# A change to a kernel

A Trainium2 kernel in Tile. Each change is traced through the code before it is run; then its result is given, and at the end why.

## The inputs

From the reference program:

~~~python
D_MODEL = 1024
BATCH = 1
SEQ = 256
DEPTH = 2
D_MIX = D_MODEL
N_ATTN_HEADS = 8
HEAD_DIM = 64
D_ATTN = N_ATTN_HEADS * HEAD_DIM
D_LRU = D_MIX - D_ATTN
N_LRU_BLOCKS = 8
LRU_BLOCK = D_LRU // N_LRU_BLOCKS
CONV_WIDTH = 4
LRU_C = 8.0
DILATED_PATTERNS = ((128, 1), (512, 4), (2048, 16))
N_BUCKETS = 32
MAX_DISTANCE = 2048
D_IN = 3 * D_ATTN + 2 * D_LRU
D_FF_DENSE = 2816
N_EXPERTS = 8
TOP_K = 2
D_FF_EXPERT = 3584
N_DENSE = (DEPTH + 1) // 2
N_MOE = DEPTH // 2
DEEPNORM_ALPHA = (2.0 * DEPTH) ** 0.25
DEEPNORM_BETA = (8.0 * DEPTH) ** -0.25
LN_EPS = 1e-5
RMS_EPS = 1e-6
NEG_INF = -1e30
kernel_name = 'hybrid_rglru_dilated_attn_moe'
f32 = jnp.float32
_drawn_inputs = setup_inputs
def setup_inputs(seed: int = 0) -> dict:
    key = jax.random.key(seed)
    ks = jax.random.split(key, 24)
    nrm = lambda k, shape, scale: jax.random.normal(k, shape, f32) * scale
    a0 = jax.random.uniform(ks[9], (DEPTH, D_LRU), f32, minval=0.9, maxval=0.999)
    s0 = a0 ** (1.0 / LRU_C)
    return {
        'x': nrm(ks[0], (BATCH, SEQ, D_MODEL), 1.0),
        'w_in': nrm(ks[1], (DEPTH, D_MODEL, D_IN), D_MODEL ** -0.5),
        'conv_w': nrm(ks[2], (DEPTH, CONV_WIDTH, 1, D_LRU), CONV_WIDTH ** -0.5),
        'conv_b': nrm(ks[3], (DEPTH, D_LRU), 0.01),
        'w_a': nrm(ks[4], (DEPTH, N_LRU_BLOCKS, LRU_BLOCK, LRU_BLOCK), LRU_BLOCK ** -0.5),
        'b_a': nrm(ks[5], (DEPTH, D_LRU), 0.01),
        'w_x': nrm(ks[6], (DEPTH, N_LRU_BLOCKS, LRU_BLOCK, LRU_BLOCK), LRU_BLOCK ** -0.5),
        'b_x': nrm(ks[7], (DEPTH, D_LRU), 0.01),
        'lru_lambda': jnp.log(s0) - jnp.log1p(-s0),
        'rel_bias': nrm(ks[8], (N_BUCKETS, N_ATTN_HEADS), 0.5),
        'g_attn': 1.0 + nrm(ks[10], (DEPTH, D_ATTN), 0.02),
        'g_lru': 1.0 + nrm(ks[11], (DEPTH, D_LRU), 0.02),
        'w_out': nrm(ks[12], (DEPTH, D_MIX, D_MODEL), D_MIX ** -0.5 * DEEPNORM_BETA),
        'ln1_g': 1.0 + nrm(ks[13], (DEPTH, D_MODEL), 0.02),
        'ln1_b': nrm(ks[14], (DEPTH, D_MODEL), 0.01),
        'ln2_g': 1.0 + nrm(ks[15], (DEPTH, D_MODEL), 0.02),
        'ln2_b': nrm(ks[16], (DEPTH, D_MODEL), 0.01),
        'ffn_w_gate': nrm(ks[17], (N_DENSE, D_MODEL, D_FF_DENSE), D_MODEL ** -0.5),
        'ffn_w_up': nrm(ks[18], (N_DENSE, D_MODEL, D_FF_DENSE), D_MODEL ** -0.5),
        'ffn_w_down': nrm(ks[19], (N_DENSE, D_FF_DENSE, D_MODEL), D_FF_DENSE ** -0.5 * DEEPNORM_BETA),
        'router_w': nrm(ks[20], (N_MOE, D_MODEL, N_EXPERTS), D_MODEL ** -0.5),
        'moe_w_gate': nrm(ks[21], (N_MOE, N_EXPERTS, D_MODEL, D_FF_EXPERT), D_MODEL ** -0.5),
        'moe_w_up': nrm(ks[22], (N_MOE, N_EXPERTS, D_MODEL, D_FF_EXPERT), D_MODEL ** -0.5),
        'moe_w_down': nrm(ks[23], (N_MOE, N_EXPERTS, D_FF_EXPERT, D_MODEL), D_FF_EXPERT ** -0.5 * DEEPNORM_BETA),
    }
def setup_inputs(seed=0):
    import zlib
    import numpy as np
    out = dict(_drawn_inputs(seed))
    spreads = {}
    factors = {'b_a': 22.949, 'b_x': 8.0, 'g_attn': 6.386, 'g_lru': 11.953}
    for name, (base, spread) in spreads.items():
        noise = np.random.default_rng([zlib.crc32(name.encode()), seed]).standard_normal(out[name].shape)
        drawn = base * np.exp(spread * noise) if base else spread * noise
        out[name] = __import__('jax').numpy.asarray(drawn.astype(out[name].dtype))
    for name, factor in factors.items():
        out[name] = (out[name] * factor).astype(out[name].dtype)
    return out
~~~

## The kernel

This version passes the check below. Parts that the changes do not touch are left out, as marked.

~~~python
import math
from contextlib import ExitStack
import concourse.bass as bass
import concourse.tile as tile
from concourse import mybir
from concourse.bass import ds
from concourse._compat import with_exitstack
F32 = mybir.dt.float32
F32R = mybir.dt.float32r
I32 = mybir.dt.int32
AF = mybir.ActivationFunctionType
ALU = mybir.AluOpType
AX = mybir.AxisListType
P = 128
D = 1024
S = 256
H = 8
DA = 512
DIN = 2560
FD = 2816
FE = 3584
E = 8
DEPTH = 2
ALPHA = (2.0 * DEPTH) ** 0.25
LN_EPS = 1e-5
RMS_EPS = 1e-6
GELU_C = math.sqrt(2.0 / math.pi)
KC = D // P
UNSEL = 1024.0
NHI = 4
NM4 = 11
NM2 = 8
NW_BASE = 3
NW_MX = 3
NW_EXTRA = 7
LOOK = 2
class WeightStream:
    def __init__(self, tc, pool, units):
        self.nc = tc.nc
        self.units = units
        self.loaded = 0
        self.n_hi = 0
        self.n_lo = 0
        self.taken = 0
        self.w = {}
        self.hl = {}
        self.owner = {}
        self.free = [(pool, f"w{j}") for j in range(NW_BASE)]
        self.ring = {p: [(pool, f"{p}{j}") for j in range(NHI)] for p in ("hi", "lo")}
        self.first = None
    def add_ring(self, pool, n):
        self.free += [(pool, f"w{j}") for j in range(n)]
        self._fill()
    def shrink_lo(self):
        self.free.append(self.ring["lo"].pop(0))
        self._fill()
    def _tile(self, slot, i, kind, dt):
        return slot[0].tile([P, 2048], dt, name=f"{kind}{i}", tag=slot[1])
    def _split_tile(self, i, kind):
        slot = self.ring[kind].pop(0)
        self.ring[kind].append(slot)
        return self._tile(slot, i, kind, F32R)
    def _fill(self):
        while self.free and self.loaded < len(self.units):
            self._load()
    def _load(self):
        i = self.loaded
        src, dims, scale = self.units[i]
        self.owner[i] = self.free.pop(0)
        w = self._tile(self.owner[i], i, "w", F32)
        v = w.rearrange("p (k n) -> p k n", k=dims[0])
        if i == 0:
            n = dims[0] // 2
            for j in range(2):
                a = slice(j * n, (j + 1) * n)
                self.nc.sync.dma_start(v[:, a, :], src[:, a, :])
                self.first[0](j + 1)
        else:
            self.nc.sync.dma_start(v, src)
        self.w[i] = w
        self.loaded += 1
    def _parts(self, i):
        scale = self.units[i][2]
        m = 2 if i == 0 or scale is not None else 1
        n = 2048 // m
        return [(slice(j * n, (j + 1) * n), scale[j] if scale is not None else None) for j in range(m)]
    def _hi(self):
        i = self.n_hi
        while self.loaded <= i:
            self._load()
        w = self.w[i]
        hi = self._split_tile(i, "hi")
        for a, sc in self._parts(i):
            if sc is None:
                self.nc.scalar.activation(hi[:, a], w[:, a], AF.Copy)
            else:
                self.nc.scalar.activation(hi[:, a], w[:, a], AF.Copy, scale=sc)
            if i == 0:
                self.first[1](0)
        self.hl[i] = [hi]
        self.n_hi += 1
    def _lo(self, engine=None):
        i = self.n_lo
        while self.n_hi <= i:
            self._hi()
        V = engine or self.nc.vector
        w = self.w.pop(i)
        hi = self.hl[i][0]
        lo = self._split_tile(i, "lo")
        for a, sc in self._parts(i):
            if sc is None:
                V.tensor_tensor(out=lo[:, a], in0=w[:, a], in1=hi[:, a].bitcast(F32), op=ALU.subtract)
            else:
                V.scalar_tensor_tensor(lo[:, a], w[:, a], sc, hi[:, a].bitcast(F32),
                                       op0=ALU.mult, op1=ALU.subtract)
            if i == 0:
                self.first[1](1)
        self.hl[i].append(lo)
        self.n_lo += 1
        self.free.append(self.owner.pop(i))
        self._fill()
    def ahead_hi(self, n=LOOK):
        while self.n_hi < min(len(self.units), self.taken + n):
            self._hi()
    def ahead(self, n=LOOK):
        while self.n_lo < min(len(self.units), self.taken + n):
            self._lo()
    def next(self, look=LOOK):
        i = self.taken
        while self.n_lo <= i:
            self._lo()
        self.taken += 1
        self.ahead(look)
        hi, lo = self.hl.pop(i)
        k = self.units[i][1][0]
        return (hi.rearrange("p (k n) -> p k n", k=k), lo.rearrange("p (k n) -> p k n", k=k))
@with_exitstack
def trunk(ctx, tc, x, xT, w_in, w_out, prm, wbd, rb, ohc, cst, ln1_g, ln1_b, ln2_g, ln2_b,
          ffn_w_gate, ffn_w_up, ffn_w_down, router_w, moe_w_gate, moe_w_up, moe_w_down, out):
    nc = tc.nc
    V, A, T, G = nc.vector, nc.scalar, nc.tensor, nc.gpsimd
    base = ctx.enter_context(tc.tile_pool(name="base", bufs=1))
    ps = ctx.enter_context(tc.tile_pool(name="ps", bufs=1, space=bass.MemoryType.PSUM))
    dram = ctx.enter_context(tc.tile_pool(name="dram", bufs=1, space=bass.MemoryType.DRAM))
    ctx.enter_context(tc.manual_schedule())
    cnt = [0]
    def sm(shape=None):
        cnt[0] += 1
        t = ps.tile([P, 512], F32, name=f"sm{cnt[0]}", tag="sm", bufs=4)
        if shape:
            t = t.rearrange("p (a b) -> p a b", a=shape)
        return t
    bank_pool = [None, None]
    def banks():
        if bank_pool[0] is not None:
            bank_pool[0].close()
        cnt[0] += 1
        bank_pool[0] = ExitStack()
        bank_pool[1] = bank_pool[0].enter_context(
            tc.tile_pool(name=f"banks{cnt[0]}", bufs=1, space=bass.MemoryType.PSUM, reuse_waits="tile"))
    def halves():
        cnt[0] += 1
        return [bank_pool[1].tile([P, 512], F32, name=f"acc{cnt[0]}_{i}", tag="acc", bufs=4) for i in range(2)]
    def big(shape=None):
        cnt[0] += 1
        t = bank_pool[1].tile([P, 1024], F32, name=f"big{cnt[0]}", tag="big", bufs=2)
        if shape:
            t = t.rearrange("p (a b) -> p a b", a=shape)
        return t
    def mm(o, l, r, first, last):
        T.matmul(o, l, r, start=first, stop=last)
    units = []
    TS = [slice(0, P), slice(P, S)]
    HS = [slice(0, 512), slice(512, 1024)]
    def kblk(w, c0, n):
        return w[:, c0:c0 + n].rearrange("(k p) e -> p k e", p=P)
    def rblk(w, r0, n):
        return w[r0:r0 + n * P, :].rearrange("(k p) e -> p k e", p=P)
    def prm_col(L, i, c):
        j = L * 72 + i * 4 + c
        return prms[:, j:j + 1]
    def ln_col(L, which, gb, k):
        j = L * 72 + 40 + which * 16 + gb * 8 + k
        return prms[:, j:j + 1]
    def mixer_units(L):
        w = w_in[L]
        for c0 in (1536, 1792, 0, 256, 512, 768, 2048, 2304):
            units.append((kblk(w, c0, 256), (8, 256), None))
        for kh in range(2):
            units.append((w[kh * 512:(kh + 1) * 512, 1024:1536].rearrange("(k p) e -> p k e", p=P), (4, 512), None))
        for c in (4, 6, 0, 2):
            sc = [prm_col(L, 8 + (c + j) // 4, (c + j) % 4) for j in range(2)]
            units.append((rblk(w_out[L], c * P, 2), (2, 1024), sc))
    NB = FE // 512
    blocks = [(e, b) for e in range(E) for b in range(NB)]
# ... lines 196 to 204 left out
        def gu_src(w, e, b, kh):
            return w[0, e, kh * 512:(kh + 1) * 512, b * 512:(b + 1) * 512].rearrange("(k p) f -> p k f", p=P)
# ... lines 207 to 216 left out
    wpool = ctx.enter_context(tc.tile_pool(name="wpool", bufs=1))
    lnp = ctx.enter_context(tc.tile_pool(name="lnp", bufs=1))
    rt = ctx.enter_context(tc.tile_pool(name="rt", bufs=1))
    mx_stack = ExitStack()
    lnq = mx_stack.enter_context(tc.tile_pool(name="lnq", bufs=1))
    prms = lnq.tile([P, 144], F32, name="prms")
    all_units()
    U = WeightStream(tc, wpool, units)
    mxs = ExitStack()
    mxp = mxs.enter_context(tc.tile_pool(name="mxp", bufs=1, side="right"))
    xh = mxp.tile([P, KC, S], F32R, name="xh")
    xl = mxp.tile([P, KC, S], F32R, name="xl")
    ax = base.tile([P, 2, D], F32, name="ax")
    csts = base.tile([P, 384], F32, name="csts")
# ... lines 231 to 233 left out
    tri = mxp.tile([P, P], F32, name="tri")
    trir = base.tile([P, P], F32R, name="trir")
    onesr = base.tile([P, P], F32R, name="onesr")
    ones = base.tile([P, 2], F32, name="ones")
    mhalf = base.tile([P, 1], F32, name="mhalf")
# ... lines 239 to 241 left out
    bias_t = mxp.tile([P, H, S], F32, name="bias_t")
    rw = lnq.tile([P, KC, E], F32, name="rw")
    def row_bcast(v):
        return bass.AP(tensor=v.tensor, offset=v.offset, ap=[[0, P], [1, D]])
    def ln_params(g, b, L):
        tg = lnq.tile([P, D], F32, name=f"lng{cnt[0]}", tag="lng")
        tb = lnq.tile([P, D], F32, name=f"lnb{cnt[0]}", tag="lnb")
        cnt[0] += 1
        nc.sync.dma_start(tg, row_bcast(g[L]))
        nc.sync.dma_start(tb, row_bcast(b[L]))
        return tg, tb
    def rsqrt(o, ms, eps, scale):
        V.tensor_scalar(o, ms, scale, eps, op0=ALU.mult, op1=ALU.add)
        G.tensor_tensor(out=o, in0=o, in1=mhalf, op=ALU.pow)
    class LayerNorm:
        def __init__(self, r, gb, o):
            self.r, self.gb, self.o = r, gb, o
            self.st = lnp.tile([P, 2, 6], F32, name=f"st{cnt[0]}", tag="st", bufs=2)
            self.mv = lnp.tile([P, 2], F32, name=f"mv{cnt[0]}", tag="mv", bufs=2)
            cnt[0] += 1
        def stats(self, hf):
            V.bn_stats(self.st[:, hf, :], self.r[:, HS[hf]])
        def apply(self):
            r, mv = self.r, self.mv
            V.bn_aggr(mv, self.st)
            rsqrt(mv[:, 1:2], mv[:, 1:2], LN_EPS, 1.0)
            for n in HS:
                V.scalar_tensor_tensor(r[:, n], r[:, n], mv[:, 0:1], self.gb[0][:, n],
                                       op0=ALU.subtract, op1=ALU.mult)
            for n in HS:
                V.scalar_tensor_tensor(self.o[:, n], r[:, n], mv[:, 1:2], self.gb[1][:, n],
                                       op0=ALU.mult, op1=ALU.add)
    def transpose_x(y, q, emit):
        p = sm(4)
        for j in range(4):
            k = q * 4 + j
            T.transpose(p[:, j, :], y[:, k * P:(k + 1) * P], ident)
        emit(slice(q * 4, q * 4 + 4), p)
    def run(mms, between={}):
        for i, m in enumerate(mms):
            if i in between:
                between[i]()
            mm(*m)
    xt = [rt.tile([P, D], F32, name=f"xt{t}") for t in range(2)]
    nsp8 = base.tile([P, 2, 4], F32, name="nsp8")
    setup = ExitStack()
    sp_ = setup.enter_context(tc.tile_pool(name="setup", bufs=1, side="right"))
    xTs = sp_.tile([P, KC, S], F32, name="xTs")
    rbs = mxp.tile([33, H], F32, name="rbs")
    ohs = mxp.tile([33, 384], F32, name="ohs")
    vb = mxp.tile([H, 384], F32, name="vb")
    ev = base.tile([P, 2, 4], F32, name="ev")
    zv = base.tile([P, 2, 4], F32, name="zv")
    z2 = base.tile([P, 2, 4], F32, name="z2")
    sr = base.tile([P, 2, 4], F32, name="sr")
    def x_load(j):
        if j < 2:
            a = slice(j * 4, j * 4 + 4)
            nc.sync.dma_start(xTs[:, a, :], xT[:, a, :])
    xs = [0, 0]
    def x_split(part):
        j = xs[part]
        xs[part] += 1
        if j < 2:
            a = slice(j * 4, j * 4 + 4)
            if part == 0:
                A.activation(xh[:, a, :], xTs[:, a, :], AF.Copy)
            else:
                V.tensor_tensor(out=xl[:, a, :], in0=xTs[:, a, :], in1=xh[:, a, :].bitcast(F32), op=ALU.subtract)
    U.first = (x_load, x_split)
# ... lines 312 to 325 left out
        V.tensor_tensor(out=ev, in0=ev, in1=lam, op=ALU.max)
        A.activation(ev, ev, AF.Exp, scale=-1.0)
        V.tensor_scalar(zv, ev, 2.0, None, op0=ALU.add)
        V.reciprocal(z2, zv)
        V.tensor_tensor(out=zv, in0=ev, in1=z2, op=ALU.mult)
        V.tensor_tensor(out=z2, in0=zv, in1=zv, op=ALU.mult)
# ... lines 332 to 335 left out
        V.tensor_tensor(out=sr, in0=sr, in1=zv, op=ALU.mult)
        V.tensor_scalar(ev, lam, -1.0, 0.0, op0=ALU.mult, op1=ALU.max)
        V.tensor_scalar(sr, sr, 2.0, None, op0=ALU.mult)
        V.tensor_tensor(out=sr, in0=sr, in1=ev, op=ALU.add)
        V.tensor_scalar(nsp8, sr, -8.0, None, op0=ALU.mult)
    def bias_setup():
# ... lines 342 to 345 left out
        vd = dram.tile([H, 384], F32, name="vd")
        vr = dram.tile([P, H, 384], F32, name="vr")
# ... lines 348 to 353 left out
    def proj_unit(p, w, o):
        wh, wl = w
        for c in range(2):
            cs = slice(c * P, (c + 1) * P)
            for k in range(KC):
                mm(p[:, c, o], wh[:, k, cs], xh[:, k, o], k == 0, False)
                mm(p[:, c, o], wh[:, k, cs], xl[:, k, o], False, False)
                mm(p[:, c, o], wl[:, k, cs], xh[:, k, o], False, k == KC - 1)
    def project():
        p = sm(2)
        proj_unit(p, U.next(), slice(0, S))
        return p
    def first_projects(prev):
# ... lines 367 to 383 left out
        return res
    def transpose_pair(src):
        p = sm(2)
        for c in range(2):
            for t in range(2):
                T.transpose(p[:, c, TS[t]], src(t, c), ident)
        return p
    def down_mm(acc, first, last, lh, ll, wh, wl):
        for hf in range(2):
            mm(acc[hf], lh, wh[:, HS[hf]], first, False)
            mm(acc[hf], lh, wl[:, HS[hf]], False, False)
        for hf in range(2):
            mm(acc[hf], ll, wh[:, HS[hf]], False, last)
    def mixer(L, pool, prev):
        def mt(shape, name, dt=F32):
            n = math.prod(shape[1:])
            tag = {1024: "m4", 512: "m2"}.get(n, name)
            return pool.tile(shape, dt, name=f"{name}_{L}", tag=tag, bufs={"m4": NM4, "m2": NM2}.get(tag, 1))
# ... lines 402 to 406 left out
        def conv(j, p):
            for c in range(2):
                cc = 2 * j + c
                A.activation(uc[:, cc, :], p[:, c, :], AF.Identity, scale=prm_col(L, 3, cc), bias=prm_col(L, 4, cc))
                for w, sh in ((2, 1), (1, 2), (0, 3)):
                    V.scalar_tensor_tensor(uc[:, cc, sh:], p[:, c, :S - sh], prm_col(L, w, cc), uc[:, cc, sh:],
                                           op0=ALU.mult, op1=ALU.add)
        def project_to(dst, j, scale):
            p = project()
            A.activation(dst[:, 2 * j:2 * j + 2, :], p, AF.Copy, scale=scale)
# ... lines 417 to 448 left out
        V.tensor_tensor(out=rg, in0=av, in1=av, op=ALU.mult)
        V.scalar_tensor_tensor(th, rg, 1.0, th, op0=ALU.add, op1=ALU.mult)
        V.tensor_tensor(out=ig, in0=ig, in1=uc, op=ALU.mult)
        project_to(kT, 1, 1.0)
        A.activation(th, th, AF.Sqrt, scale=-0.25)
        V.tensor_tensor(out=ig, in0=ig, in1=th, op=ALU.mult)
# ... lines 455 to 458 left out
        def project_gate(j):
            p = project()
            o = slice(2 * j, 2 * j + 2)
            A.activation(gt[:, o, :], p, AF.Copy)
            A.activation(tg[:, o, :], p, AF.Square)
        project_gate(0)
# ... lines 465 to 467 left out
        Z = mt([P, 2, H], "Z")
        sc = []
        for par in range(2):
            pr = slice(par * 64, par * 64 + 64)
            s0 = sm(4)
            s1 = big(4)
            for c in range(4):
                mm(s0[:, c, :], qT[pr, c, 0:P], kT[pr, c, 0:P], True, True)
            for c in range(4):
                mm(s1[:, c, :], qT[pr, c, P:S], kT[pr, c, :], True, True)
            sc.append((s0, s1))
        def exps(par):
            for t, Pt in enumerate((P0[par], P1[par])):
                for c in range(4):
                    h = 2 * c + par
                    A.activation(Pt[:, c, :], Pt[:, c, :], AF.Exp, bias=mx[:, t, par, c:c + 1],
                                 accum_out=Z[:, t, h:h + 1])
        for par in range(2):
            s0, s1 = sc[par]
            hs = slice(par * 4, par * 4 + 4)
            V.tensor_tensor(out=P0[par], in0=s0, in1=bias_t[:, hs, P:S], op=ALU.add)
            V.tensor_reduce(out=mx[:, 0, par, :], in_=P0[par], op=ALU.max, axis=AX.X, negate=True)
# ... lines 490 to 497 left out
        V.tensor_scalar(tg, tg, 0.044715, 1.0, op0=ALU.mult, op1=ALU.add)
        V.tensor_tensor(out=tg, in0=tg, in1=gt, op=ALU.mult)
        A.activation(tg, tg, AF.Tanh, scale=GELU_C)
        V.scalar_tensor_tensor(gt, tg, 1.0, gt, op0=ALU.add, op1=ALU.mult)
        V.tensor_tensor(out=gt, in0=gt, in1=uc, op=ALU.mult)
        for kh in range(2):
            wh, wl = U.next(2 - kh)
            for t in range(2):
                for k in range(4):
                    kk = kh * 4 + k
                    mm(pv[t], xh[:, kk, TS[t]], wh[:, k, :], kk == 0, False)
                    mm(pv[t], xh[:, kk, TS[t]], wl[:, k, :], False, False)
                    mm(pv[t], xl[:, kk, TS[t]], wh[:, k, :], False, kk == KC - 1)
        for t in range(2):
            A.activation(vt[:, t, :], pv[t], AF.Copy)
        if L == DEPTH - 1:
            mxs.close()
            U.add_ring(moe_stack.enter_context(tc.tile_pool(name="wr", bufs=1, side="right",
                                                            reuse_waits="tile")), NW_MX)
        Lh = mt([P, 4, S], "Lh", F32R)
        Ll = mt([P, 4, S], "Ll", F32R)
        rl = mt([P, 2], "rl")
        ra = mt([P, 2], "ra")
        PTa = [mt([P, 2, 4, P], f"PTa{par}") for par in range(2)]
        PTb = [mt([P, 4, P], f"PTb{par}") for par in range(2)]
        A.activation(Lh, gt, AF.Copy)
        V.tensor_tensor(out=Ll, in0=gt, in1=Lh.bitcast(F32), op=ALU.subtract)
        for par in range(2):
            pa = big(8)
# ... lines 527 to 531 left out
            for c in range(4):
                T.transpose(pb[:, c, :], P1[par][:, c, P:S], ident)
            A.activation(PTa[par].rearrange("p j c q -> p (j c) q"), pa, AF.Copy)
            V.tensor_copy(PTb[par], pb)
        A.activation(tg, gt, AF.Square)
        V.reciprocal(Z, Z)
        r = [ax[:, t, :] for t in range(2)]
        pl = [None, None]
        def out_l(u):
            wh, wl = U.next(2)
            for t in range(2):
                if u == 0:
                    pl[t] = big(2)
                p = pl[t]
                for j in range(2):
                    c = 2 * u + j
                    down_mm((p[:, 0, :], p[:, 1, :]), c == 0, c == 3, Lh[:, c, TS[t]], Ll[:, c, TS[t]],
                            wh[:, j, :], wl[:, j, :])
        def out_r(t):
            V.scalar_tensor_tensor(r[t], pl[t].rearrange("p a b -> p (a b)"), rl[:, t:t + 1], r[t],
                                   op0=ALU.mult, op1=ALU.add)
        if L == 0:
            V.tensor_scalar(ax, ax, ALPHA, None, op0=ALU.mult)
        U.ahead(2)
        out_l(0)
# ... lines 557 to 565 left out
        O = mt([P, 2, H, 64], "O")
# ... lines 567 to 595 left out
        def mms(t, hf):
            p = pas[t][hf] = sm()
            n = HS[hf]
            m = []
            for c in range(4):
                wh, wl = wA[c // 2]
                m.append((p, Ah[:, c, TS[t]], wh[:, c % 2, n], c == 0, False))
                m.append((p, Ah[:, c, TS[t]], wl[:, c % 2, n], False, False))
            for c in range(4):
                m.append((p, Al[:, c, TS[t]], wA[c // 2][0][:, c % 2, n], False, c == 3))
            return m
        def add(t, hf):
            n = HS[hf]
            V.scalar_tensor_tensor(r[t][:, n], pas[t][hf], ra[:, t:t + 1], r[t][:, n], op0=ALU.mult, op1=ALU.add)
        return mms, add, gb
    def dense(pool, prev):
        nfp = FD // 256
        def split(src):
            hhl = pool.tile([P, 2, 2, S], F32R, name=f"hhl{cnt[0]}", tag="m4", bufs=NM4)
            cnt[0] += 1
            A.activation(hhl[:, 0], src, AF.Copy)
            V.tensor_tensor(out=hhl[:, 1], in0=src, in1=hhl[:, 0].bitcast(F32), op=ALU.subtract)
            return hhl
        def glu(pg, pu):
            sg = pool.tile([P, 2, S], F32, name=f"sg{cnt[0]}", tag="m2", bufs=NM2)
            A.activation(sg, pg, AF.Silu)
            V.tensor_tensor(out=sg, in0=sg, in1=pu, op=ALU.mult)
            return split(sg)
        def down(fp, t, w, hhl):
            for j in range(2):
                down_mm(acc[t], fp == 0 and j == 0, fp == nfp - 1 and j == 1,
                        hhl[:, 0, j, TS[t]], hhl[:, 1, j, TS[t]], w[0][:, j, :], w[1][:, j, :])
        px = first_projects(prev)
        banks()
        gb = ln_params(ln2_g, ln2_b, 0)
        acc = [halves(), halves()]
        sg = pool.tile([P, 2, S], F32, name="sgx", tag="m2", bufs=NM2)
        for t in range(2):
            A.activation(sg[:, t, :], px[t][:, 0, :], AF.Silu)
            V.tensor_tensor(out=sg[:, t, :], in0=sg[:, t, :], in1=px[t][:, 1, :], op=ALU.mult)
        for fp in range(1, nfp):
            pg = project()
            if fp == 1:
                hprev = split(transpose_pair(lambda t, c: sg[:, t, c * P:(c + 1) * P]))
            pu = project()
            if fp == nfp - 1:
                U.ahead(3)
            hcur = glu(pg, pu)
            if fp < nfp - 1:
                w = U.next()
                for t in range(2):
                    down(fp - 1, t, w, hprev)
            hprev, hold = hcur, hprev
        U._lo(G)
        w = [U.next(1), U.next(0)]
        hh = [hold, hprev]
        def mms(t, hf):
            n = HS[hf]
            m = []
            for c in range(4):
                h, (wh, wl) = hh[c // 2], w[c // 2]
                m.append((acc[t][hf], h[:, 0, c % 2, TS[t]], wh[:, c % 2, n], False, False))
                m.append((acc[t][hf], h[:, 0, c % 2, TS[t]], wl[:, c % 2, n], False, False))
                m.append((acc[t][hf], h[:, 1, c % 2, TS[t]], wh[:, c % 2, n], False, c == 3))
            return m
        def add(t, hf):
            n = HS[hf]
            V.tensor_tensor(out=ax[:, t, n], in0=ax[:, t, n], in1=acc[t][hf], op=ALU.add)
        return mms, add, gb
    setup.close()
    moe_stack = ExitStack()
    mpool = mx_stack.enter_context(tc.tile_pool(name="mpool", bufs=1))
    def x_emit(t):
        def emit(a, p):
            h = xh[:, a, TS[t]]
            A.activation(h, p, AF.Copy)
            V.tensor_tensor(out=xl[:, a, TS[t]], in0=p, in1=h.bitcast(F32), op=ALU.subtract)
        return emit
    def scaled(t):
        A.activation(ax[:, t, :], xt[t], AF.Copy, scale=ALPHA)
    def boundary(f):
        mms, add, gb = f
        ln = [LayerNorm(ax[:, t, :], gb, xt[t]) for t in range(2)]
        for hf in range(2):
            run(mms(0, hf))
            add(0, hf)
            ln[0].stats(hf)
        ln[0].apply()
        run(mms(1, 0))
        add(1, 0)
        ln[1].stats(0)
        run(mms(1, 1), {8: lambda: transpose_x(xt[0], 0, x_emit(0)), 11: lambda: transpose_x(xt[0], 1, x_emit(0))})
        U.ahead_hi(3)
        scaled(0)
        add(1, 1)
        ln[1].stats(1)
        ln[1].apply()
        def rest():
            U.ahead(2)
            scaled(1)
        return [lambda: transpose_x(xt[1], 0, x_emit(1)), lambda: transpose_x(xt[1], 1, x_emit(1)), rest]
    f = mixer(0, mpool, None)
    f = dense(mpool, f)
    f = mixer(1, mpool, f)
    xf = [mpool.tile([P, 4, S], F32, name=f"xf{q}", tag="m4", bufs=NM4) for q in range(2)]
    def xf_emit(t):
        def emit(a, p):
            A.activation(xf[a.start // 4][:, :, TS[t]], p, AF.Copy)
        return emit
    mms, add, gb = f
    ln = [LayerNorm(ax[:, t, :], gb, xt[t]) for t in range(2)]
    for t in range(2):
        for hf in range(2):
            run(mms(t, hf))
            add(t, hf)
            ln[t].stats(hf)
        ln[t].apply()
    plg = sm()
    for t in range(2):
        for q in range(2):
            transpose_x(xt[t], q, xf_emit(t))
        for k in range(KC):
            mm(plg[:, t * E:(t + 1) * E], xf[k // 4][:, k % 4, TS[t]], rw[:, k, :], k == 0, k == KC - 1)
        scaled(t)
        if t == 0:
            U._hi()
    U.ahead_hi(4)
    mx_stack.close()
    banks()
    ep = moe_stack.enter_context(tc.tile_pool(name="ep", bufs=1, reuse_waits="tile"))
    wx = moe_stack.enter_context(tc.tile_pool(name="wx", bufs=1, side="right", reuse_waits="tile"))
    U.add_ring(wx, NW_EXTRA)
    for i in range(2):
        U._lo(G)
    lg = rt.tile([P, 2, E], F32, name="lg")
    cmp = ep.tile([P, 2, E, 2, E], F32, name="cmp", tag="oht")
    rank = rt.tile([P, 2, E], F32, name="rank")
    sel = rt.tile([P, 2, E], F32R, name="sel")
    pr = rt.tile([P, 2, E], F32, name="pr")
    pos = rt.tile([P, 2, E], F32, name="pos")
    mxl = rt.tile([P, 2], F32, name="mxl")
    zs = rt.tile([P, 2], F32, name="zs")
    cntf = rt.tile([P, 1], F32, name="cntf")
    cnti = rt.tile([1, 1], I32, name="cnti")
# ... lines 740 to 742 left out
    V.tensor_tensor(out=cmp[:, :, :, 0, :], in0=lj, in1=le, op=ALU.is_equal)
    V.tensor_tensor(out=cmp[:, :, :, 0, :], in0=cmp[:, :, :, 0, :], in1=jmask, op=ALU.mult)
    V.tensor_tensor(out=cmp[:, :, :, 1, :], in0=lj, in1=le, op=ALU.is_gt)
    V.tensor_reduce(out=rank, in_=cmp.rearrange("p t e a j -> p t e (a j)"), op=ALU.add, axis=AX.X)
    V.tensor_scalar(sel, rank, 1.5, None, op0=ALU.is_lt)
# ... lines 748 to 752 left out
    def one_hot(pool, posc, name):
        oh = pool.tile([P, 2, P], F32, name=name, tag="oh")
        for t in range(2):
            V.tensor_scalar(oh[:, t, :], iota, posc(t), None, op0=ALU.is_equal)
        return oh
    def gather(oh, dst):
        for q in range(2):
            p = sm(4)
            for j in range(4):
                k = q * 4 + j
                for t in range(2):
                    mm(p[:, j, :], xt[t][:, k * P:(k + 1) * P], oh[:, t, :], t == 0, t == 1)
            dst(q, p)
    def transposed_one_hot(pool, oh, name):
        p = sm()
        for t in range(2):
            T.transpose(p[:, t * P:(t + 1) * P], oh[:, t, :], ident)
        oht = pool.tile([P, 2, P], F32R, name=name, tag="oht")
        V.tensor_copy(oht, p[:, 0:2 * P].rearrange("p (t n) -> p t n", t=2))
        return oht
    def y_split(pool, a, name):
        y = [pool.tile([P, 512], F32R, name=f"{name}{i}", tag=f"y{i}") for i in range(2)]
        A.activation(y[0], a, AF.Copy)
        V.tensor_tensor(out=y[1], in0=a, in1=y[0].bitcast(F32), op=ALU.subtract)
        return y
    def combine(oht, y, hf, prc):
        for t in range(2):
            p = sm()
            mm(p, oht[:, t, :], y[0], True, False)
            mm(p, oht[:, t, :], y[1], False, True)
            V.scalar_tensor_tensor(ax[:, t, HS[hf]], p, prc(t), ax[:, t, HS[hf]], op0=ALU.mult, op1=ALU.add)
    st = {}
    ohe = {}
    def expert_one_hot(e):
        ohe[e] = one_hot(ep, lambda t: pos[:, t, e:e + 1], f"oh{e}")
    def start_expert(e):
        gh = ep.tile([P, KC, P], F32R, name=f"gh{e}", tag="gh")
        gl = ep.tile([P, KC, P], F32R, name=f"gl{e}", tag="gl")
        def dst(q, p):
            a = slice(q * 4, q * 4 + 4)
            A.activation(gh[:, a, :], p, AF.Copy)
            V.tensor_tensor(out=gl[:, a, :], in0=p, in1=gh[:, a, :].bitcast(F32), op=ALU.subtract)
        gather(ohe[e], dst)
        st[e] = (gh, gl)
    def moe_project(gh, gl, between=None):
        p = sm()
        for kh in range(2):
            wh, wl = U.next()
            if kh == 1 and between is not None:
                between()
            for k in range(4):
                kk = kh * 4 + k
                mm(p, gh[:, kk, :], wh[:, k, :], kk == 0, False)
                mm(p, gh[:, kk, :], wl[:, k, :], False, False)
                mm(p, gl[:, kk, :], wh[:, k, :], False, kk == KC - 1)
        return p
    acc = {}
    def transpose_block(e, b, h):
        p = sm(4)
        for j in range(4):
            T.transpose(p[:, j, :], h[:, j * P:(j + 1) * P], ident)
        hh = ep.tile([P, 4, P], F32R, name=f"hh{e}_{b}", tag="hh")
        hl = ep.tile([P, 4, P], F32R, name=f"hl{e}_{b}", tag="hl")
        A.activation(hh, p, AF.Copy)
        V.tensor_tensor(out=hl, in0=p, in1=hh.bitcast(F32), op=ALU.subtract)
        return hh, hl
    def down_block(e, b, h, hh, hl):
        if b == 0:
            acc[e] = halves()
        a = acc[e]
        for u in range(2):
            wh, wl = U.next()
            for j in range(2):
                c = u * 2 + j
                first = b == 0 and c == 0
                last = b == NB - 1 and c == 3
                for hf in range(2):
                    n = slice(hf * 512, (hf + 1) * 512)
                    mm(a[hf], hh[:, c, :], wh[:, j, n], first, False)
                    mm(a[hf], hh[:, c, :], wl[:, j, n], False, False)
                for hf in range(2):
                    n = slice(hf * 512, (hf + 1) * 512)
                    mm(a[hf], hl[:, c, :], wh[:, j, n], False, last)
    def finish_expert(e):
        oht = transposed_one_hot(ep, ohe[e], f"oht{e}")
        for hf in range(2):
            y = y_split(ep, acc[e][hf], f"y{e}_{hf}_")
            yield
            combine(oht, y, hf, lambda t: pr[:, t, e:e + 1])
    expert_one_hot(0)
    V.tensor_reduce(out=mxl, in_=lg, op=ALU.max, axis=AX.X, negate=True)
    for t in range(2):
        A.activation(pr[:, t, :], lg[:, t, :], AF.Exp, bias=mxl[:, t:t + 1])
    A.activation(zs, mxl, AF.Silu)
    U.ahead(4)
# ... lines 848 to 851 left out
    V.tensor_reduce(out=cntf, in_=pc[:, 0:E], op=ALU.max, axis=AX.X)
    V.tensor_copy(cnti, cntf[0:1, 0:1])
    V.tensor_tensor(out=pr, in0=pr, in1=selv, op=ALU.mult)
    V.tensor_reduce(out=zs, in_=pr, op=ALU.add, axis=AX.X)
    V.reciprocal(zs, zs)
    V.tensor_tensor(out=pr, in0=pr, in1=zs[:, :, None].to_broadcast([P, 2, E]), op=ALU.mult)
    pend = None
    for e, b in blocks:
        gh, gl = st[e]
        hhl = []
        pg = moe_project(gh, gl, None if pend is None else lambda: hhl.extend(transpose_block(*pend)))
        h = ep.tile([P, 512], F32, name=f"h{e}_{b}", tag="h")
        A.activation(h, pg, AF.Silu)
        if b == 1 and e > 0:
            next(fin)
        pu = moe_project(gh, gl)
        V.tensor_tensor(out=h, in0=h, in1=pu, op=ALU.mult)
        if b == NB - 1 and e + 1 < E:
            start_expert(e + 1)
            expert_one_hot(e)
        if pend is not None:
            down_block(*pend, *hhl)
            if b == 1 and e > 0:
                next(fin, None)
            if b == 0:
                fin = finish_expert(e - 1)
                next(fin)
        if b == 2:
            expert_one_hot(min(e + 1, E - 1))
        pend = (e, b, h)
    down_block(*pend, *transpose_block(*pend))
    gbt = wpool.tile([P, 2, D], F32, name="gb2", tag="w0")
    nc.sync.dma_start(gbt[:, 0, :], row_bcast(ln2_g[1]))
    nc.sync.dma_start(gbt[:, 1, :], row_bcast(ln2_b[1]))
    gb2 = (gbt[:, 0, :], gbt[:, 1, :])
    for _ in finish_expert(E - 1):
        pass
    moe_stack.close()
    mc = nc.values_load(cnti[0:1, 0:1], min_val=0, max_val=S)
    with tc.If(mc > P):
        with tc.For_i(0, E, 1) as e:
            with tc.tile_pool(name="ov", bufs=1) as ov, tc.tile_pool(name="ow", bufs=2) as ow:
                pc = ov.tile([P, 2], F32, name="pc")
                wc = ov.tile([P, 2], F32, name="wc")
                for src, dst in ((pos, pc), (pr, wc)):
                    V.tensor_copy(dst[:, :, None], src[:, :, ds(e, 1)])
                V.tensor_scalar(pc, pc, -float(P), None, op0=ALU.add)
                oh = one_hot(ov, lambda t: pc[:, t:t + 1], "oho")
                gx = ov.tile([P, KC, P], F32, name="gx")
                def dst(q, p):
                    A.activation(gx[:, q * 4:q * 4 + 4, :], p, AF.Copy)
                gather(oh, dst)
                oacc = halves()
                for b in range(NB):
                    pgu = []
                    for w in (moe_w_gate, moe_w_up):
                        p = sm()
                        for kh in range(2):
                            wt = ow.tile([P, 4, 512], F32, name=f"wo{cnt[0]}", tag="wo")
                            nc.sync.dma_start(wt, w[0, ds(e, 1), kh * 512:(kh + 1) * 512, b * 512:(b + 1) * 512]
                                              .rearrange("o (k p) f -> p (o k) f", p=P))
                            for k in range(4):
                                kk = kh * 4 + k
                                mm(p, gx[:, kk, :], wt[:, k, :], kk == 0, kk == KC - 1)
                        pgu.append(p)
                    h = ov.tile([P, 512], F32, name=f"ho{b}", tag="ho")
# ... lines 918 to 922 left out
                    hT = ov.tile([P, 4, P], F32, name=f"hT{b}", tag="hT")
                    A.activation(hT, p, AF.Copy)
                    for u in range(2):
                        wt = ow.tile([P, 2, D], F32, name=f"wd{b}_{u}", tag="wo")
                        r0 = b * 512 + u * 256
                        nc.sync.dma_start(wt, moe_w_down[0, ds(e, 1), r0:r0 + 256, :]
                                          .rearrange("o (k p) d -> p (o k) d", p=P))
                        for j in range(2):
                            c = u * 2 + j
                            for hf in range(2):
                                mm(oacc[hf], hT[:, c, :], wt[:, j, hf * 512:(hf + 1) * 512],
                                   b == 0 and c == 0, b == NB - 1 and c == 3)
                oht = transposed_one_hot(ov, oh, "ohto")
                for hf in range(2):
                    combine(oht, y_split(ov, oacc[hf], f"yo{hf}_"), hf, lambda t: wc[:, t:t + 1])
    for t in range(2):
        ln = LayerNorm(ax[:, t, :], gb2, xt[t])
        for hf in range(2):
            ln.stats(hf)
        ln.apply()
        nc.sync.dma_start(out[t * P:(t + 1) * P, :], xt[t])
    bank_pool[0].close()
_NAMES = ["x", "xT", "w_in", "w_out", "prm", "wbd", "rb", "ohc", "cst", "ln1_g", "ln1_b", "ln2_g", "ln2_b",
          "ffn_w_gate", "ffn_w_up", "ffn_w_down", "router_w", "moe_w_gate", "moe_w_up", "moe_w_down"]
def _layout(i):
    import numpy as np
    f = np.float32
    a = {k: np.ascontiguousarray(v) for k, v in i.items()}
    r = {k: a[k] for k in _NAMES if k in a}
    x = a["x"].reshape(S, D)
    r["x"] = x
    r["xT"] = np.ascontiguousarray(x.T.reshape(KC, P, S).transpose(1, 0, 2))
    def cols(v):
        return v.reshape(-1, 4, P).transpose(2, 0, 1).reshape(P, -1)
    prm = []
    for L in range(DEPTH):
        prm.append(cols(np.concatenate([a["conv_w"][L, :, 0], a["conv_b"][L][None], a["b_a"][L][None],
                                        a["b_x"][L][None], a["lru_lambda"][L][None], a["g_attn"][L][None],
                                        a["g_lru"][L][None]])))
        prm += [a[n][L].reshape(KC, P).T for n in ("ln1_g", "ln1_b", "ln2_g", "ln2_b")]
    r["prm"] = np.ascontiguousarray(np.concatenate(prm, axis=1))
    wbd = np.zeros((DEPTH, P, 2, 4, P), f)
    for g, n in enumerate(("w_a", "w_x")):
        for c in range(4):
            for s in range(2):
                o = slice(s * 64, s * 64 + 64)
                wbd[:, o, g, c, o] = a[n][:, 2 * c + s]
    r["wbd"] = wbd
# ... lines 971 to 988 left out
    cst[:, 256:384] = np.tile((np.arange(8)[None] < np.arange(8)[:, None]).reshape(1, 64), 2)
    r["cst"] = cst
    return r
def kernel(**inputs):
# ... lines 993 to 998 left out
    for name in _NAMES:
        v = data[name]
        arrays[f"in_{name}_dram"] = v
        args.append(nc.dram_tensor(f"in_{name}_dram", v.shape, mybir.dt.from_np(v.dtype), kind="ExternalInput").ap())
    args.append(nc.dram_tensor("out_0_dram", (S, D), F32, kind="ExternalOutput").ap())
# ... lines 1004 to 1008 left out
~~~

## The check

Each version is built for the chip and then run in the instruction-level simulator with its race detector on. The run must end, and the outputs must be finite and agree with the reference within bounds. A version can fail by a data race, a semaphore race, a deadlock, NaN or inf, wrong values, a read of memory that it has not written, or a refusal by the build. The simulator fills memory that was never written with NaN and refuses most reads of bytes that still belong to an earlier tile. Tile gives a tile its slot at its first write; tiles of one tag take their slots in the order in which the code first writes them, while other ready work may be reordered; a deadlock over slots is found when the kernel is built.

## Change 1, to the kernel above

~~~diff
--- before.py
+++ after.py
@@ -55,7 +55,8 @@
         self.free.append(self.ring["lo"].pop(0))
         self._fill()
     def _tile(self, slot, i, kind, dt):
-        return slot[0].tile([P, 2048], dt, name=f"{kind}{i}", tag=slot[1])
+        k, n = self.units[i][1]
+        return slot[0].tile([P, k, n], dt, name=f"{kind}{i}", tag=slot[1])
     def _split_tile(self, i, kind):
         slot = self.ring[kind].pop(0)
         self.ring[kind].append(slot)
@@ -68,22 +69,26 @@
         src, dims, scale = self.units[i]
         self.owner[i] = self.free.pop(0)
         w = self._tile(self.owner[i], i, "w", F32)
-        v = w.rearrange("p (k n) -> p k n", k=dims[0])
-        if i == 0:
-            n = dims[0] // 2
-            for j in range(2):
-                a = slice(j * n, (j + 1) * n)
-                self.nc.sync.dma_start(v[:, a, :], src[:, a, :])
-                self.first[0](j + 1)
-        else:
-            self.nc.sync.dma_start(v, src)
         self.w[i] = w
         self.loaded += 1
+        if i == 0:
+            for j, (a, _) in enumerate(self._parts(i)):
+                self.nc.sync.dma_start(w[a], src[a])
+                self.first[0](j + 1)
+        elif i == len(self.units) - 1:
+            for a, _ in self._parts(i):
+                self.nc.sync.dma_start(w[a], src[a])
+        else:
+            self.nc.sync.dma_start(w, src)
     def _parts(self, i):
-        scale = self.units[i][2]
-        m = 2 if i == 0 or scale is not None else 1
-        n = 2048 // m
-        return [(slice(j * n, (j + 1) * n), scale[j] if scale is not None else None) for j in range(m)]
+        _, (k, n), scale = self.units[i]
+        if scale is not None:
+            return [((slice(None), slice(j, j + 1)), scale[j]) for j in range(2)]
+        if i == 0:
+            return [((slice(None), slice(j * k // 2, (j + 1) * k // 2)), None) for j in range(2)]
+        if i == len(self.units) - 1:
+            return [((slice(None), slice(None), slice(j * n // 2, (j + 1) * n // 2)), None) for j in range(2)]
+        return [((slice(None),), None)]
     def _hi(self):
         i = self.n_hi
         while self.loaded <= i:
@@ -92,9 +97,9 @@
         hi = self._split_tile(i, "hi")
         for a, sc in self._parts(i):
             if sc is None:
-                self.nc.scalar.activation(hi[:, a], w[:, a], AF.Copy)
+                self.nc.scalar.activation(hi[a], w[a], AF.Copy)
             else:
-                self.nc.scalar.activation(hi[:, a], w[:, a], AF.Copy, scale=sc)
+                self.nc.scalar.activation(hi[a], w[a], AF.Copy, scale=sc)
             if i == 0:
                 self.first[1](0)
         self.hl[i] = [hi]
@@ -109,9 +114,9 @@
         lo = self._split_tile(i, "lo")
         for a, sc in self._parts(i):
             if sc is None:
-                V.tensor_tensor(out=lo[:, a], in0=w[:, a], in1=hi[:, a].bitcast(F32), op=ALU.subtract)
+                V.tensor_tensor(out=lo[a], in0=w[a], in1=hi[a].bitcast(F32), op=ALU.subtract)
             else:
-                V.scalar_tensor_tensor(lo[:, a], w[:, a], sc, hi[:, a].bitcast(F32),
+                V.scalar_tensor_tensor(lo[a], w[a], sc, hi[a].bitcast(F32),
                                        op0=ALU.mult, op1=ALU.subtract)
             if i == 0:
                 self.first[1](1)
@@ -131,9 +136,7 @@
             self._lo()
         self.taken += 1
         self.ahead(look)
-        hi, lo = self.hl.pop(i)
-        k = self.units[i][1][0]
-        return (hi.rearrange("p (k n) -> p k n", k=k), lo.rearrange("p (k n) -> p k n", k=k))
+        return self.hl.pop(i)
 @with_exitstack
 def trunk(ctx, tc, x, xT, w_in, w_out, prm, wbd, rb, ohc, cst, ln1_g, ln1_b, ln2_g, ln2_b,
           ffn_w_gate, ffn_w_up, ffn_w_down, router_w, moe_w_gate, moe_w_up, moe_w_down, out):
@@ -512,7 +515,7 @@
             A.activation(vt[:, t, :], pv[t], AF.Copy)
         if L == DEPTH - 1:
             mxs.close()
-            U.add_ring(moe_stack.enter_context(tc.tile_pool(name="wr", bufs=1, side="right",
+            U.add_ring(ring_stack.enter_context(tc.tile_pool(name="wr", bufs=1, side="right",
                                                             reuse_waits="tile")), NW_MX)
         Lh = mt([P, 4, S], "Lh", F32R)
         Ll = mt([P, 4, S], "Ll", F32R)
@@ -664,6 +667,7 @@
         return mms, add, gb
     setup.close()
     moe_stack = ExitStack()
+    ring_stack = ExitStack()
     mpool = mx_stack.enter_context(tc.tile_pool(name="mpool", bufs=1))
     def x_emit(t):
         def emit(a, p):
@@ -723,7 +727,7 @@
     mx_stack.close()
     banks()
     ep = moe_stack.enter_context(tc.tile_pool(name="ep", bufs=1, reuse_waits="tile"))
-    wx = moe_stack.enter_context(tc.tile_pool(name="wx", bufs=1, side="right", reuse_waits="tile"))
+    wx = ring_stack.enter_context(tc.tile_pool(name="wx", bufs=1, side="right", reuse_waits="tile"))
     U.add_ring(wx, NW_EXTRA)
     for i in range(2):
         U._lo(G)
@@ -770,8 +774,8 @@
         oht = pool.tile([P, 2, P], F32R, name=name, tag="oht")
         V.tensor_copy(oht, p[:, 0:2 * P].rearrange("p (t n) -> p t n", t=2))
         return oht
-    def y_split(pool, a, name):
-        y = [pool.tile([P, 512], F32R, name=f"{name}{i}", tag=f"y{i}") for i in range(2)]
+    def y_split(pool, a, name, tags=("y0", "y1")):
+        y = [pool.tile([P, 512], F32R, name=f"{name}{i}", tag=tags[i]) for i in range(2)]
         A.activation(y[0], a, AF.Copy)
         V.tensor_tensor(out=y[1], in0=a, in1=y[0].bitcast(F32), op=ALU.subtract)
         return y
@@ -811,28 +815,32 @@
         p = sm(4)
         for j in range(4):
             T.transpose(p[:, j, :], h[:, j * P:(j + 1) * P], ident)
-        hh = ep.tile([P, 4, P], F32R, name=f"hh{e}_{b}", tag="hh")
-        hl = ep.tile([P, 4, P], F32R, name=f"hl{e}_{b}", tag="hl")
+        if (e, b) == blocks[-1]:
+            hh, hl = [ep.tile([P, KC, P], F32R, name=f"{n}x", tag=n)[:, 0:4, :] for n in ("gh", "gl")]
+        else:
+            hh, hl = [ep.tile([P, 4, P], F32R, name=f"{n}{e}_{b}", tag=n) for n in ("hh", "hl")]
         A.activation(hh, p, AF.Copy)
         V.tensor_tensor(out=hl, in0=p, in1=hh.bitcast(F32), op=ALU.subtract)
         return hh, hl
-    def down_block(e, b, h, hh, hl):
+    def down_block(e, b, h, hh, hl, between=None):
         if b == 0:
             acc[e] = halves()
         a = acc[e]
         for u in range(2):
             wh, wl = U.next()
-            for j in range(2):
-                c = u * 2 + j
-                first = b == 0 and c == 0
-                last = b == NB - 1 and c == 3
-                for hf in range(2):
-                    n = slice(hf * 512, (hf + 1) * 512)
-                    mm(a[hf], hh[:, c, :], wh[:, j, n], first, False)
-                    mm(a[hf], hh[:, c, :], wl[:, j, n], False, False)
-                for hf in range(2):
-                    n = slice(hf * 512, (hf + 1) * 512)
-                    mm(a[hf], hl[:, c, :], wh[:, j, n], False, last)
+            if u == 1 and between is not None:
+                between()
+            split = (e, b, u) == (E - 1, NB - 1, 1)
+            for hfs in ((0,), (1,)) if split else ((0, 1),):
+                for j in range(2):
+                    c = u * 2 + j
+                    first = b == 0 and c == 0
+                    last = b == NB - 1 and c == 3
+                    for hf in hfs:
+                        mm(a[hf], hh[:, c, :], wh[:, j, HS[hf]], first, False)
+                        mm(a[hf], hh[:, c, :], wl[:, j, HS[hf]], False, False)
+                    for hf in hfs:
+                        mm(a[hf], hl[:, c, :], wh[:, j, HS[hf]], False, last)
     def finish_expert(e):
         oht = transposed_one_hot(ep, ohe[e], f"oht{e}")
         for hf in range(2):
@@ -862,6 +870,8 @@
         pg = moe_project(gh, gl, None if pend is None else lambda: hhl.extend(transpose_block(*pend)))
         h = ep.tile([P, 512], F32, name=f"h{e}_{b}", tag="h")
         A.activation(h, pg, AF.Silu)
+        if e == 0 and b == 0:
+            U.shrink_lo()
         if b == 1 and e > 0:
             next(fin)
         pu = moe_project(gh, gl)
@@ -870,7 +880,11 @@
             start_expert(e + 1)
             expert_one_hot(e)
         if pend is not None:
-            down_block(*pend, *hhl)
+            tail = []
+            if (e, b) == blocks[-1]:
+                down_block(*pend, *hhl, lambda: tail.extend(transpose_block(e, b, h)))
+            else:
+                down_block(*pend, *hhl)
             if b == 1 and e > 0:
                 next(fin, None)
             if b == 0:
@@ -879,14 +893,12 @@
         if b == 2:
             expert_one_hot(min(e + 1, E - 1))
         pend = (e, b, h)
-    down_block(*pend, *transpose_block(*pend))
-    gbt = wpool.tile([P, 2, D], F32, name="gb2", tag="w0")
+    gbt = wpool.tile([P, 2, D], F32, name="gb2", tag=next(tag for pool, tag in U.free if pool is wpool))
     nc.sync.dma_start(gbt[:, 0, :], row_bcast(ln2_g[1]))
     nc.sync.dma_start(gbt[:, 1, :], row_bcast(ln2_b[1]))
-    gb2 = (gbt[:, 0, :], gbt[:, 1, :])
-    for _ in finish_expert(E - 1):
-        pass
-    moe_stack.close()
+    oht_last = transposed_one_hot(ep, ohe[E - 1], f"oht{E - 1}")
+    down_block(*pend, *tail)
+    ring_stack.close()
     mc = nc.values_load(cnti[0:1, 0:1], min_val=0, max_val=S)
     with tc.If(mc > P):
         with tc.For_i(0, E, 1) as e:
@@ -935,12 +947,17 @@
                 oht = transposed_one_hot(ov, oh, "ohto")
                 for hf in range(2):
                     combine(oht, y_split(ov, oacc[hf], f"yo{hf}_"), hf, lambda t: wc[:, t:t + 1])
+    gb2 = (gbt[:, 0, :], gbt[:, 1, :])
+    ln = [LayerNorm(ax[:, t, :], gb2, xt[t]) for t in range(2)]
+    for hf in range(2):
+        y = y_split(ep, acc[E - 1][hf], f"y{E - 1}_{hf}_", (("y0", "y1"), ("hh", "hl"))[hf])
+        combine(oht_last, y, hf, lambda t: pr[:, t, E - 1:E])
+        for t in range(2):
+            ln[t].stats(hf)
     for t in range(2):
-        ln = LayerNorm(ax[:, t, :], gb2, xt[t])
-        for hf in range(2):
-            ln.stats(hf)
-        ln.apply()
+        ln[t].apply()
         nc.sync.dma_start(out[t * P:(t + 1) * P, :], xt[t])
+    moe_stack.close()
     bank_pool[0].close()
 _NAMES = ["x", "xT", "w_in", "w_out", "prm", "wbd", "rb", "ohc", "cst", "ln1_g", "ln1_b", "ln2_g", "ln2_b",
           "ffn_w_gate", "ffn_w_up", "ffn_w_down", "router_w", "moe_w_gate", "moe_w_up", "moe_w_down"]
~~~

### Trace

1. The hunks in order.
- `_tile` makes [P, k, n] tiles instead of [P, 2048].
- `_load` indexes `w[a]`/`src[a]` and splits the last unit's DMA in two.
- `_parts` returns index tuples, used in `_hi` and `_lo`; `next` returns `self.hl.pop(i)`.
- Pools "wr" and "wx" move from `moe_stack` to the new `ring_stack`.
- `y_split` takes tags. The last `transpose_block` uses tags gh/gl.
- `down_block` gets `between` and, in its final unit, half-by-half order.
- `U.shrink_lo()` is called in block (0,0).
- The last block's transposes move into `down_block` of (7,5).
- `gbt` picks a free wpool tag; `oht_last` is made before the last `down_block`.
- Only `ring_stack` closes before the `If`. The last combine and the statistics follow it, then `moe_stack.close()`.

2. Shapes. Printed units are (8,256), (4,512) and (2,1024), all 2048 elements, so each tag keeps 8 KiB per partition. Unit 0 has k=8: slices 0:4 and 4:8 replace flat 0:1024 and 1024:2048, the same bytes. A scaled unit has k=2: slices 0:1 and 1:2 are the old halves with `scale[j]`. The last unit splits n=1024 at 512, and DMA, hi and lo all use that cut; together the pieces cover the tile. The units in the partly omitted `all_units` are not all visible, but the old flat rearrange already demanded that k divide 2048.

3. `next` used to return 3-D views and now returns 3-D tiles in a two-element list; `wh, wl = U.next()` still unpacks and `wh[:, k, cs]` names the same element. `first_projects` is partly left out; it receives objects of equal shape. Incrementing `loaded` before the DMA is harmless, since `x_load` does not read it.

4. Does `shrink_lo` take a slot that is still needed? After `U.ahead(4)` with taken=t, lo tiles t..t+3 fill the four slots. The two `next` calls of the first `moe_project` leave taken=t+2 and n_lo=t+4. `ring["lo"][0]` then belongs to lo(t), whose matmuls are already issued in `pg`. The weight DMA into it must wait for those matmuls, which need nothing later than themselves.

5. Three lo slots remain. The next `U.next()` makes taken=t+3 and writes lo(t+4) over lo(t+1), also read in `pg`. Generally `next` for i writes lo(i+2) over lo(i-1), whose matmuls come earlier in code. `down_block` is the same: at u=1 the replaced lo is u=0's, already traced. No circular wait forms. An unseen earlier call of `shrink_lo` cannot be excluded from omitted lines; no printed line makes one.

6. The last block, e=7 b=6. `pg` transposes h(7,5) inside `between`, then h(7,6) is written, `pu` runs, and the multiply finishes h. `down_block(7,5)` at u=1 calls the lambda immediately, so e, b, h are (7, 6, current h), and `tail` receives two entries before use. The new "ghx"/"glx" need the slots of st[7]; the last readers are `pu`'s matmuls, earlier in code. No `start_expert` follows, since `e + 1 < E` is false. Only columns 0:4 are written and only `hh[:, c, :]` with c up to 3 is read, so no unwritten byte is touched. The (7,5) tiles hh/hl remain in their own slots meanwhile.

7. The transposes interrupt open accumulation groups in acc[7]. They write an "sm" bank, while acc tiles hold other banks. The PSUM page of the Trainium skill limits `first_mm` clearing to the bank written, so acc's partial sums survive.

8. Final unit order: for hf=0, j=0 and 1 run, then for hf=1. Each half sees hh·wh, hh·wl and hl·wh for c=2 and 3, with `last` at c=3 on hl. No product is dropped or doubled, and `first` is false.

9. `oht_last`: `expert_one_hot(min(e + 1, E - 1))` at b=2 of e=7 makes ohe[7] again. `finish_expert(6)` ends at b=1 through `next(fin, None)`, so tag "oht" has no remaining reader. `transposed_one_hot` fills it before the `If`, and `ep` stays open until after the last combine.

10. `gbt`: when the loop ends, taken is len−2 and `ahead(2)` has brought n_lo to len, so every owner is back in `U.free`, wpool ones included. The generator therefore finds a tag, w0..w2 or the shrunk lo. Its last weight tile has had its subtraction traced. No later load can take the tag, because units are exhausted. The slot is 8 KiB, as is [P,2,1024].

11. Can the overflow block destroy acc[7]? Tag "acc" has four slots: e=6 uses one pair and e=7 the other. `oacc = halves()` asks for two more; acc[6] was last read by `y_split` for its second half at (7,1), so its pair is free while acc[7] stays live. "sm" takes the other four banks, eight in all. `banks()` before the experts made a fresh pool and no `big` follows.

12. Pool nesting: ep is on the left; wr and wx are on the right and close together, newest first. ov and ow open on the left above ep and close before it. Wpool is 11·8=88 KiB and ep about 20; xt and ax take 16, ov about 14, ow 16, and the small tiles a few. That is far under 208 KiB. During the experts the pools hold the same sizes as before, so nothing grew there.

13. The tail. hf=0 uses y0/y1, last read by expert 6's combine. hf=1 uses hh/hl, last read by `down_block(7,5)`; [P,512] matches [P,4,128] in bytes. `combine` updates ax[:, t, HS[hf]] for both t, and `stats(hf)` follows for both, so bn_stats reads completed halves. `st` and `mv` have bufs=2 for the two live objects. Overflow contributions now precede expert 7's; both are additions to ax, so the sum keeps its terms. xt is overwritten only in `apply`, after the overflow gathers. `y_split` has one PSUM input on VectorE, which the PSUM page allows.

14. Remaining order: `V.tensor_tensor` producing hl and ScalarE producing hh both follow the transposes, whose input h precedes them; no engine queue waits on a later entry of its own. The new 3-D operands of ScalarE, VectorE and GpSimd keep partitions in dim 0.

15. Weighing: nothing in the printed lines leads to a failure. The riskiest access is acc[7], read after the conditional block; `bufs=4` in `halves()` closes it, as acc[6]'s pair serves `oacc`. Next is the donated lo slot, closed by `self.ahead(look)` with look 2 needing only three lo tiles. The forecast is that the check is met.

Verdict before the run: it passes the check (chance of passing: 85 in 100).

### Result

The version passed the check.

## Why change 1 passed

A near version deadlocked:

~~~text
DeadlockException: Deadlock detected!
  line 1021, in kernel: with tile.TileContext(nc) as tc:
~~~

From that version to this one:

~~~diff
--- before.py
+++ after.py
@@ -897,5 +897,5 @@
     nc.sync.dma_start(gbt[:, 0, :], row_bcast(ln2_g[1]))
     nc.sync.dma_start(gbt[:, 1, :], row_bcast(ln2_b[1]))
-    oht = transposed_one_hot(ep, ohe[E - 1], f"oht{E - 1}")
+    oht_last = transposed_one_hot(ep, ohe[E - 1], f"oht{E - 1}")
     down_block(*pend, *tail)
     ring_stack.close()
@@ -952,5 +952,5 @@
     for hf in range(2):
         y = y_split(ep, acc[E - 1][hf], f"y{E - 1}_{hf}_", (("y0", "y1"), ("hh", "hl"))[hf])
-        combine(oht, y, hf, lambda t: pr[:, t, E - 1:E])
+        combine(oht_last, y, hf, lambda t: pr[:, t, E - 1:E])
         for t in range(2):
             ln[t].stats(hf)
~~~

The riskiest point is the name of the one-hot tile used after the conditional block. `trunk` builds it from `ep` before `with tc.If(mc > P):` and reads it after that block. Inside the block, in the same Python function, stands `oht = transposed_one_hot(ov, oh, "ohto")`. The rule is Python's own: `with` and `for` open no scope, so that line rebinds any `oht` of `trunk`, whatever `mc` is when the program runs.

The near version differs only by that name. Its final `combine(oht, y, hf, ...)` therefore received the overflow tile of `ov`, whose pool had already closed, instead of expert 7's tile. It failed with `DeadlockException: Deadlock detected!` at the `TileContext` line. The message names no pair. No program came of it.

Here `oht_last = transposed_one_hot(ep, ohe[E - 1], f"oht{E - 1}")` keeps its own name, no printed line rebinds it, and `combine(oht_last, y, hf, ...)` reads it before `moe_stack.close()`. In the earlier kernel `finish_expert` held its own local `oht` and was exhausted before the block, which protected it. The tail's other carried names, such as `acc`, `pr`, `gbt`, `ax` and `xt`, are not rebound by the printed lines of the block.

On a chip. No chip run of this version is shown, and a pass in the simulator leaves that open.

The trace in hindsight. The decisive question is only half closed: step 9 shows that the `ep` tile is filled before the `If` and that its pool stays open, but does not ask whether the block rebinds the Python name. Step 15 ranks `acc[7]` and the donated lo slot as riskiest, while the near version broke on `oht`.

The recounts hold: three lo slots suffice with look 2, lo(i+2) replaces lo(i-1), and `oacc` takes the pair of `acc[6]`. The pass settles for this check the slot doubts of steps 4 to 6 and 9 to 13. Steps 2 and 5 lean in part on the left-out `all_units` lines and a possible unseen `shrink_lo` call.

To carry over. When a change carries a tile across an inline block that opens and closes its own pools, check that no assignment in that block reuses the tile's Python name in the same function, because the later read would then use a tile of a closed pool.
